# A change to a kernel

A Trainium2 kernel in Tile. Each change is traced through the code before it is run; then its result is given, and at the end why.

## The inputs

From the reference program:

~~~python
D_MODEL = 1024
BATCH = 1
SEQ = 256
DEPTH = 2
N_MIXERS = 2
N_LAYERS_A = (DEPTH + 1) // 2
N_LAYERS_B = DEPTH // 2
EPS = 1e-6
N_MOD = 6
MLA_HEADS = 16
Q_LORA = 512
KV_LORA = 256
QK_NOPE = 64
QK_ROPE = 32
V_HEAD = 64
ROPE_THETA = 10000.0
Q_BLOCK = 128
MASK_VALUE = -1e30
GDN_HEADS = 8
GDN_DK = 128
GDN_DV = 128
CONV_K = 4
CHUNK = 64
D_FF = 2816
N_EXPERTS = 8
TOP_K = 2
D_FF_EXPERT = 1408
MLA_IN = Q_LORA + KV_LORA + QK_ROPE
GDN_QKV = 2 * GDN_HEADS * GDN_DK + GDN_HEADS * GDN_DV
GDN_IN = GDN_QKV + GDN_HEADS * GDN_DV + 2 * GDN_HEADS
kernel_name = 'hybrid_mla_gdn_moe_adaln'
_drawn_inputs = setup_inputs
def setup_inputs(seed: int = 0) -> dict:
    key = jax.random.key(seed)
    ks = iter(jax.random.split(key, 40))
    f32 = jnp.float32
    def nrm(shape, fan_in, scale=1.0):
        return jax.random.normal(next(ks), shape, f32) * (scale * fan_in ** -0.5)
    def gain(shape):
        return 1.0 + 0.05 * jax.random.normal(next(ks), shape, f32)
    D = D_MODEL
    A, Bn = N_LAYERS_A, N_LAYERS_B
    x = jax.random.normal(next(ks), (BATCH, SEQ, D), f32)
    c = jax.random.normal(next(ks), (BATCH, D), f32)
    positions = jnp.broadcast_to(jnp.arange(SEQ, dtype=jnp.int32)[None, :], (BATCH, SEQ))
    dt = jnp.exp(jax.random.uniform(next(ks), (Bn, GDN_HEADS), f32,
                                    minval=jnp.log(0.001), maxval=jnp.log(0.1)))
    return {
        'x': x,
        'c': c,
        'positions': positions,
        'ada_w': nrm((DEPTH, D, N_MOD * D), D, 0.5),
        'ada_b': 0.02 * jax.random.normal(next(ks), (DEPTH, N_MOD * D), f32),
        'norm_mix': gain((DEPTH, D)),
        'norm_ffn': gain((DEPTH, D)),
        'mla_w_in': nrm((A, D, MLA_IN), D),
        'mla_q_norm': gain((A, Q_LORA)),
        'mla_w_qb': nrm((A, Q_LORA, MLA_HEADS * (QK_NOPE + QK_ROPE)), Q_LORA),
        'mla_kv_norm': gain((A, KV_LORA)),
        'mla_w_kvb': nrm((A, KV_LORA, MLA_HEADS * (QK_NOPE + V_HEAD)), KV_LORA),
        'mla_w_out': nrm((A, MLA_HEADS * V_HEAD, D), MLA_HEADS * V_HEAD),
        'ffn_w_gate_up': nrm((A, D, 2 * D_FF), D),
        'ffn_w_down': nrm((A, D_FF, D), D_FF),
        'gdn_w_in': nrm((Bn, D, GDN_IN), D),
        'gdn_conv_w': nrm((Bn, CONV_K, GDN_QKV), CONV_K),
        'gdn_a_log': jnp.log(jax.random.uniform(next(ks), (Bn, GDN_HEADS), f32,
                                                minval=1.0, maxval=16.0)),
        'gdn_dt_bias': dt + jnp.log(-jnp.expm1(-dt)),
        'gdn_out_norm': gain((Bn, GDN_DV)),
        'gdn_w_out': nrm((Bn, GDN_HEADS * GDN_DV, D), GDN_HEADS * GDN_DV),
        'moe_w_router': nrm((Bn, D, N_EXPERTS), D),
        'moe_w_gate_up': nrm((Bn, N_EXPERTS, D, 2 * D_FF_EXPERT), D),
        'moe_w_down': nrm((Bn, N_EXPERTS, D_FF_EXPERT, D), D_FF_EXPERT),
        'final_norm': gain((D,)),
    }
def setup_inputs(seed=0):
    import zlib
    import numpy as np
    out = dict(_drawn_inputs(seed))
    spreads = {}
    factors = {'mla_q_norm': 8.0,
     'mla_kv_norm': 4.982,
     'gdn_a_log': 3.283,
     'gdn_out_norm': 12.73,
     'norm_ffn': 3.283}
    for name, (base, spread) in spreads.items():
        noise = np.random.default_rng([zlib.crc32(name.encode()), seed]).standard_normal(out[name].shape)
        drawn = base * np.exp(spread * noise) if base else spread * noise
        out[name] = __import__('jax').numpy.asarray(drawn.astype(out[name].dtype))
    for name, factor in factors.items():
        out[name] = (out[name] * factor).astype(out[name].dtype)
    return out
~~~

## The kernel

This version passes the check below. Parts that the changes do not touch are left out, as marked.

~~~python
from contextlib import ExitStack
import concourse.bass as bass
import concourse.tile as tile
from concourse import mybir
from concourse._compat import with_exitstack
F32 = mybir.dt.float32
F32R = mybir.dt.float32r
BF16 = mybir.dt.bfloat16
I32 = mybir.dt.int32
AF = mybir.ActivationFunctionType
OP = mybir.AluOpType
AX = mybir.AxisListType
D = 1024
S = 256
ND = 8
# ... lines 16 to 19 left out
AHEAD = 6
# ... lines 21 to 36 left out
def hybrid_kernel(ctx: ExitStack, tc: tile.TileContext, rope_rows, x, c, positions, ada_w, ada_b,
# ... lines 38 to 42 left out
    cst = ctx.enter_context(tc.tile_pool(name="cst", bufs=1))
    wrw = ctx.enter_context(tc.tile_pool(name="wrw", bufs=10))
    hx = ctx.enter_context(tc.tile_pool(name="hx", bufs=1))
# ... lines 46 to 48 left out
    adp = ada_stack.enter_context(tc.tile_pool(name="adp", bufs=2, side="right"))
    phases = []
    banks = {}
    def phase(name, nmm=4):
# ... lines 53 to 55 left out
        banks["pool"] = phases[-1].enter_context(
            tc.tile_pool(name=name + "_ps", bufs=1, space=bass.MemoryType.PSUM, reuse_waits="tile"))
        banks["mm"], banks["acc"] = nmm, 8 - nmm
        return phases[-1].enter_context(tc.tile_pool(name=name, bufs=2, reuse_waits="tile"))
    sm = phase("sm_mla", 3)
    def bigt(shape, dt=F32, name="big", tag=None, bufs=1):
        return sm.tile(shape, dt, name=name, tag=tag or name, bufs=bufs)
    def mm_bank(name="mm"):
        return banks["pool"].tile([128, 512], F32, name=name, tag="mm", bufs=banks["mm"])
    def acc_bank(name="acc"):
        return banks["pool"].tile([128, 512], F32, name=name, tag="acc", bufs=banks["acc"])
    mm = nc.tensor.matmul
# ... lines 68 to 71 left out
    ident = cst.tile([128, 128], F32)
# ... lines 73 to 81 left out
    col_of = {}
# ... lines 83 to 89 left out
        col_of[name] = r0
# ... lines 91 to 100 left out
    cols = cst.tile([128, 39], F32)
    adab = cst.tile([128, 2, 6, 8], F32)
    convw = cst.tile([128, 4, 24], F32)
    csil = cst.tile([128, 8], F32)
    pt = acc_bank("pt")
    nc.tensor.transpose(pt[:, 0:8], crow, ident[:8, :8])
    nc.scalar.activation(csil, pt[:, 0:8], AF.Silu)
    pt = acc_bank("pt")
    nc.tensor.transpose(pt[:, 0:39], rows, ident[:39, :39])
    nc.vector.tensor_copy(cols, pt[:, 0:39])
    pt = acc_bank("pt")
    nc.tensor.transpose(pt[:, 0:96], arow, ident[:96, :96])
    nc.vector.tensor_copy(adab.rearrange("p l m k -> p (l m k)"), pt[:, 0:96])
    nc.tensor.transpose(pt[:, 128:224], vrow, ident[:96, :96])
    nc.vector.tensor_copy(convw.rearrange("p i k -> p (i k)"), pt[:, 128:224])
    def col(name, i):
        return cols[:, col_of[name] + i:col_of[name] + i + 1]
    def wload(srcs, shape, name="w", ring=None):
        raw = (ring or wrw).tile(shape, F32, name=name, tag="w")
        for dst, src in srcs(raw):
            nc.sync.dma_start(dst, src)
        return raw
    nsplit = [0]
    pool_share = [0]
    def half_tiles(shape):
        pool = wsp
        if more_halves:
            more_halves.append(0)
            if len(more_halves) % 6 in (2, 3):
                pool = more_halves[0]
        return pool.tile(shape, F32R, name="whi", tag="hi"), pool.tile(shape, F32R, name="wlo", tag="lo")
    def wsplit(raw, shape, views=None):
        hi, lo = half_tiles(shape)
        nsplit[0] += 1
        eng = nc.gpsimd if pool_share[0] and nsplit[0] % pool_share[0] == 0 else nc.vector
        for rv, dv in views or [(lambda t: t, lambda t: t)]:
            nc.scalar.copy(dv(hi), rv(raw))
            eng.tensor_tensor(dv(lo), rv(raw), dv(hi).bitcast(F32), op=OP.subtract)
        return hi, lo
    def kcols(w, c0, n):
        return w.rearrange("(k p) c -> p k c", p=128)[:, :, c0:c0 + n]
    def wtile(w, c0, n, kpt=4, views=None):
        res = []
        for k0 in range(0, w.shape[0] // 128, kpt):
            raw = wload(lambda t: [(t, kcols(w, c0, n)[:, k0:k0 + kpt])], [128, kpt, n])
            hi, lo = wsplit(raw, [128, kpt, n], views)
            res += [(hi[:, k], lo[:, k]) for k in range(kpt)]
        return res
    def mmw(ps, wk, b, rhi, rlo, first=True, last=True, m=128):
        for k, (h, l) in enumerate(wk):
            mm3(ps, h[:, b:b + m], l[:, b:b + m], rhi[:, k, :], rlo[:, k, :],
                first and k == 0, last and k == len(wk) - 1)
    def mmw2(ps, wk, rhi, rlo):
        n = len(wk)
        for k, (h, l) in enumerate(wk):
            for b in range(2):
                o, c = ps[:, b * S:(b + 1) * S], slice(b * 128, (b + 1) * 128)
                mm(o, lhsT=h[:, c], rhs=rhi[:, k, :], start=k == 0 and b == 0, stop=False, skip_group_check=True)
                mm(o, lhsT=h[:, c], rhs=rlo[:, k, :], start=False, stop=False, skip_group_check=True)
                mm(o, lhsT=l[:, c], rhs=rhi[:, k, :], start=False, stop=k == n - 1, skip_group_check=True)
    def mm3(ps, lhi, llo, rhi, rlo, first, last):
        mm(ps, lhsT=lhi, rhs=rhi, start=first, stop=False)
# ... lines 163 to 189 stand in the diff
        steps = [(v, k) for v in vectors for k in range(8)]
        raws = {}
        def load(i):
            if i < len(steps):
                (layer, m), k = steps[i]
                raws[i] = adp.tile([128, D], F32, name="adaw", tag="w")
                wv = ada_w[layer].rearrange("(k p) c -> p k c", p=128)
                (nc.sync).dma_start(raws[i], wv[:, k, m * D:(m + 1) * D])
        load(0)
        for i, (v, k) in enumerate(steps):
            load(i + 1)
            raw = raws.pop(i)
            if k == 0:
                acc = ada_acc()
            s = csil[:, k:k + 1].to_broadcast([128, D])
            if i % 2 or 24 <= i < 64:
                nc.scalar.activation(raw if k else acc, raw, AF.Copy, scale=csil[:, k:k + 1])
            else:
                nc.gpsimd.tensor_tensor(raw if k else acc, raw, s, op=OP.mult)
            if k:
                nc.gpsimd.tensor_tensor(acc, acc, raw, op=OP.add)
# ... lines 211 to 216 left out
    def pump(n=1):
        for _ in range(n):
            next(pool_ada, None)
            pumped[0] += 1
    def finish_ada(lag=2, bank=None):
        for v in [v for v in done if pumped[0] >= done[v][1] + lag]:
            yield from ada_fin(*v, done.pop(v)[0], bank or mm_bank)
    def ada_dve(layer, m, acc):
        wv = ada_w[layer].rearrange("(k p) c -> p k c", p=128)
        for k in range(8):
            raw = sm.tile([128, D], F32, name="adaw", tag="adaw", bufs=2)
            nc.sync.dma_start(raw, wv[:, k, m * D:(m + 1) * D])
            if k:
                nc.vector.scalar_tensor_tensor(acc, in0=raw, scalar=csil[:, k:k + 1], in1=acc,
                                               op0=OP.mult, op1=OP.add)
            else:
                nc.vector.tensor_scalar(acc, raw, csil[:, 0:1], None, op0=OP.mult)
            yield
    def ada_fin(layer, m, acc, bank=mm_bank):
        ps = bank("ada")
        for j in range(4):
            mm(ps[32 * j:32 * j + 32, :S], lhsT=ones32, rhs=acc[:, j * S:(j + 1) * S], start=True, stop=True,
               tile_position=(0, 32 * j))
        row = adp.tile([128, S], F32, name="adarow", tag="row", bufs=1)
        nc.vector.tensor_copy(row, ps[:, :S])
        yield
        pt = bank("adat")
        for cc in range(2):
            nc.tensor.transpose(pt[:, cc * 128:(cc + 1) * 128], row[:, cc * 128:(cc + 1) * 128], ident)
        nc.vector.tensor_tensor(
            modT[layer, m].rearrange("p (j c) -> p j c", c=2),
            pt[:, :S].rearrange("p (c j r) -> p j c r", c=2, j=4)[:, :, :, 0],
            adab[:, layer, m].rearrange("p (j c) -> p j c", c=2), op=OP.add)
    scl = {(l, w): cst.tile([128, 8], F32, name=f"scl{l}{w}") for l in range(2) for w in range(2)}
    def ada_scale(layer, which):
        name = "nm" if which == 0 else "nf"
        m = 1 if which == 0 else 4
        g = cols[:, col_of[name] + 8 * layer:col_of[name] + 8 * layer + 8]
        nc.vector.scalar_tensor_tensor(scl[layer, which][:, :], in0=modT[layer, m][:, :], scalar=1.0,
                                       in1=g, op0=OP.add, op1=OP.mult)
    def rsqrt(r, x, n):
# ... lines 258 to 261 left out
        for _ in range(3):
# ... lines 263 to 265 left out
    def rsqrt_pool(r, x, t):
        ri = r.bitcast(I32)
        nc.gpsimd.tensor_scalar(ri, x.bitcast(I32), -0.5, float(0x5f3759df), op0=OP.mult, op1=OP.add)
        for _ in range(3):
# ... lines 270 to 273 left out
    def square_x(d):
        q = sm.tile([128, S], F32, name="sq", tag="sq", bufs=4)
        nc.scalar.activation(q, xT[:, d, :], AF.Square)
        return q
    class Squares:
        def __init__(self, n, bank):
            self.n, self.i, self.ps = n, 0, bank("ss")
        def add(self, q):
            for t in range(2):
                mm(self.ps[:, t:t + 1], lhsT=q[:, t * 128:(t + 1) * 128], rhs=ones32[:, 0:1],
                   start=self.i == 0 and t == 0, stop=self.i == self.n - 1, skip_group_check=True)
            self.i += 1
        def add_x(self, d):
            self.add(square_x(d))
        def rstd(self, n):
            xe = cst.tile([128, 2], F32, name="xe2", tag="xe2", bufs=2)
            r = cst.tile([128, 2], F32, name="r2", tag="r2", bufs=2)
            nc.vector.tensor_scalar(xe, self.ps[:, 0:2], 1.0 / n, EPS, op0=OP.mult, op1=OP.add)
            rsqrt(r, xe, 2)
            return r
# ... lines 294 to 317 stand in the diff
            p = mm_bank("dump")
            for t in range(2):
                nc.tensor.transpose(p[:, t * 128:(t + 1) * 128], xT[:, i, t * 128:(t + 1) * 128], ident)
            o = sm.tile([128, S], F32, name="dumpo", tag="sq", bufs=4)
            nc.vector.tensor_copy(o, p[:, :S])
            nc.sync.dma_start(out.rearrange("o (t p) d -> p (o t) d", p=128)[:, :, i * 128:(i + 1) * 128],
                              o.rearrange("p (t f) -> p t f", t=2))
    class Flow:
        def __init__(self, slabs, uses, on_pool, live):
            self.slabs, self.uses, self.on_pool, self.live = slabs, uses, on_pool, live
# ... lines 328 to 333 stand in the diff
            while self.loads < min(upto + 1, len(self.slabs)):
                src, shape, _ = self.slabs[self.loads]
                self.raw[self.loads] = wload(src if callable(src) else lambda t: [(t, src)], shape)
                self.loads += 1
        def split(self, now):
            i = self.splits
            self.load(i)
            _, shape, views = self.slabs[i]
            raw = self.raw.pop(i)
            hi, lo = half_tiles(shape)
            eng = nc.gpsimd if self.on_pool(i) else nc.vector
            vs = views or [(lambda t: t, lambda t: t)]
            for rv, dv in vs:
                nc.scalar.copy(dv(hi), rv(raw))
            def sub():
                if self.low.pop(i, None):
                    for rv, dv in vs:
                        eng.tensor_tensor(dv(lo), rv(raw), dv(hi).bitcast(F32), op=OP.subtract)
            self.low[i] = sub
            if now:
                sub()
            else:
                self.later(1, sub)
            self.slab[i] = [(hi[:, k], lo[:, k]) for k in range(shape[1])]
            self.splits += 1
        def tick(self):
            self.slot += 1
            for fn in self.due.pop(self.slot, ()):
                fn()
        def begin(self):
            self.u += 1
            self.tick()
            for i in self.uses[self.u]:
                while self.splits <= i:
                    self.split(True)
# ... lines 369 to 378 stand in the diff
                got = next(g, "end")
                if got == "end":
                    self.sides.remove(g)
                elif got != "free":
                    live += 1
                if live == self.live:
                    break
        def idle(self):
            self.tick()
            self.advance()
        def drain(self):
            while self.sides or self.due:
                self.idle()
    OUT_USES = [(t,) for t in range(4) for _ in range(2)] + [(4 + t,) for t in range(4)] * 2
    def out_slabs(w):
        return [(kcols(w, t * 256, 256)[:, k0:k0 + 4], [128, 4, 256], None) for k0 in (0, 4) for t in range(4)]
    def out_proj(flow, s0, hi, lo, gate, ready, before_last, blocks):
        bank = [mm_bank("res") for _ in range(3)]
        def rows(j, t, ks):
            while not all(k in ready for k in ks):
                flow.idle()
            flow.begin()
            for k in ks:
                h, l = flow.slab[s0 + j][k % 4]
                for b in range(2):
                    o, c = bank[t][:, b * S:(b + 1) * S], slice(b * 128, (b + 1) * 128)
                    mm(o, lhsT=h[:, c], rhs=hi[:, k, :], start=k == 0 and b == 0, stop=False, skip_group_check=True)
                    mm(o, lhsT=h[:, c], rhs=lo[:, k, :], start=False, stop=False, skip_group_check=True)
                    mm(o, lhsT=l[:, c], rhs=hi[:, k, :], start=False, stop=k == 7, skip_group_check=True)
            flow.advance()
        for t in range(4):
            if t == 3:
                bank.append(acc_bank("res"))
# ... lines 412 to 420 left out
        for t in range(4):
            rows(4 + t, t, (6, 7))
            for b in range(2):
                d = 2 * t + b
                nc.vector.scalar_tensor_tensor(xT[:, d, :], in0=bank[t][:, b * S:(b + 1) * S],
                                               scalar=gate[:, d:d + 1], in1=xT[:, d, :], op0=OP.mult, op1=OP.add)
# ... lines 427 to 431 left out
    ang = sm.tile([128, S], F32, name="ang", tag="nt")
    nn = sm.tile([128, S], F32, name="nn", tag="nt")
# ... lines 434 to 437 left out
    for sft in (20, 10, 0):
        nc.vector.tensor_scalar(nn, ang, 1.0 / (2 * math.pi * 2 ** sft), MAGIC, op0=OP.mult, op1=OP.add)
        nc.vector.tensor_scalar(nn, nn, MAGIC, None, op0=OP.subtract)
# ... lines 441 to 445 left out
    nc.gpsimd.affine_select(out=upper, in_=upper, pattern=[[1, 128]], base=-1, channel_multiplier=-1,
                            compare_op=OP.is_ge, fill=0.0)
    halfpi = cst.tile([128, 1], F32)
    nc.vector.memset(halfpi, math.pi / 2)
    cosT = sm.tile([128, S], F32, name="cosT", bufs=1)
    sinT = sm.tile([128, S], F32, name="sinT", bufs=1)
# ... lines 452 to 459 stand in the diff
        for b in range(2):
            for t in range(2):
                nc.tensor.transpose(p[:, b * S + t * 128:b * S + (t + 1) * 128],
                                    xtok[:, t, (d + b) * 128:(d + b + 1) * 128], ident)
# ... lines 464 to 470 stand in the diff
    lat_l = bigt([128, 6, S], F32R, "lat_l")
    KT = [bigt([128, 8, S], name=f"KT{i}") for i in range(2)]
    QT = [bigt([128, 8, S], name=f"QT{i}") for i in range(2)]
    V = bigt([128, 2, D], name="V")
    identb = sm.tile([128, 128], BF16, name="identb", bufs=1)
    nc.vector.tensor_copy(identb, ident)
    maskb = sm.tile([128, 128], BF16, name="maskb", bufs=1)
    nc.gpsimd.memset(maskb, 0.0)
    nc.gpsimd.affine_select(out=maskb, in_=maskb, pattern=[[-1, 128]], base=0, channel_multiplier=1,
                            compare_op=OP.is_ge, fill=-1e30)
    VIEW_KV = [(lambda a, s=s: a.rearrange("p k (h e) -> p k h e", e=128)[:, :, :, s * 64:s * 64 + 64],
                lambda a, s=s: a.rearrange("p k (s h e) -> p k s h e", s=2, e=64)[:, :, s]) for s in range(2)]
# ... lines 483 to 493 stand in the diff
        t, i = int(name[1]), len(slabs)
        at[name] = i
        if name[0] == "k":
            slabs.append((kcols(w_kvb, t * 512, 512), [128, 2, 512], VIEW_KV))
            uses += [(i,)] * 2
        else:
            slabs += [(kcols(w_qb, t * 384, 384)[:, k0:k0 + 2], [128, 2, 384], VIEW_Q) for k0 in (0, 2)]
            uses += [(i, i + 1)] * 3
# ... lines 502 to 510 stand in the diff
    q3 = slice(96, 128)
    kr = sm.tile([128, S], F32, name="kr", bufs=1)
    def latent(i, gname, j, ps):
# ... lines 514 to 522 stand in the diff
            ks = sm.tile([128, S], F32, name="ks", tag="nt", bufs=2)
            nc.vector.stream_shuffle(ks[q3, :], kr[q3, :], swap)
            nc.vector.tensor_tensor(kr[q3, :], kr[q3, :], cosT[q3, :], op=OP.mult)
            nc.vector.tensor_tensor(ks[q3, :], ks[q3, :], sinT[q3, :], op=OP.mult)
            nc.vector.tensor_tensor(kr[q3, :], kr[q3, :], ks[q3, :], op=OP.add)
        flow.later(1, turn)
        flow.later(2, lambda: nc.scalar.copy(KT[0][64:96, :, :], kr[q3, None, :].to_broadcast([32, 8, S])))
        flow.later(6, lambda: nc.scalar.copy(KT[1][64:96, :, :], kr[q3, None, :].to_broadcast([32, 8, S])))
    def latent_rms(name, first, nblk, n):
        sq = Squares(nblk, acc_bank)
        for i in range(first, first + nblk):
            sq.add(lsq[i])
        yield
        rt = sq.rstd(n)
        yield
        yield
        rb = in_rows(rt, acc_bank)
        r = sm.tile([128, S], F32, name=name, bufs=1)
        nc.scalar.copy(r, rb)
        rms[name] = r, rt
    heads, ready = {}, set()
    scale = (NOPE + ROPE) ** -0.5
    OTh = hx.tile([128, 8, S], F32R, name="OTh", tag="hhi")
    OTl = hx.tile([128, 8, S], F32R, name="OTl", tag="hlo")
    def attend(hp):
        scs, Ps, PTs, sts = [], [], [], []
        for s in range(2):
            h = 2 * hp + s
            Q, K = QT[h // 8][0:96, h % 8, :], KT[h // 8][0:96, h % 8, :]
            ps = acc_bank("sc")
            scs.append(ps)
            mm(ps[:, 0:128], lhsT=Q[:, 0:128], rhs=K[:, 0:128], start=True, stop=True, skip_group_check=True)
            mm(ps[:, 128:384], lhsT=Q[:, 128:256], rhs=K, start=False, stop=True, skip_group_check=True)
            mm(ps.rearrange("p (a b) -> p a b", b=128)[:, 0:3:2, :], lhsT=identb,
               rhs=maskb[:, None, :].to_broadcast([128, 2, 128]), start=False, stop=True, skip_group_check=True)
        for s in range(2):
            ps = scs[s]
            st = sm.tile([128, 6], F32, name="st", tag="st", bufs=6)
            sts.append(st)
# ... lines 562 to 565 left out
        for s in range(2):
            P = sm.tile([128, 384], F32, name="P", tag="P", bufs=5)
            Ps.append(P)
            for u, c in enumerate((slice(0, 128), slice(128, 384))):
                nc.scalar.activation(P[:, c], scs[s][:, c], AF.Exp, bias=sts[s][:, 2 + u:3 + u], scale=scale,
# ... lines 571 to 574 left out
        for s in range(2):
            for u, c in enumerate((slice(0, 128), slice(128, 384))):
                nc.vector.tensor_scalar(Ps[s][:, c], Ps[s][:, c], sts[s][:, u:u + 1], None, op0=OP.mult)
        yield
        for s in range(2):
            pt = acc_bank("pT")
            for i in range(3):
                nc.tensor.transpose(pt[:, i * 128:(i + 1) * 128], Ps[s][:, i * 128:(i + 1) * 128], ident)
            PT = sm.tile([128, 384], F32, name="PT", tag="PT", bufs=3)
            nc.scalar.copy(PT, pt[:, 0:384])
            PTs.append(PT)
        yield
        po = acc_bank("po")
        for u, (r, c) in enumerate(((slice(0, 256), slice(0, 256)), (slice(256, 384), slice(128, 256)))):
            for s in range(2):
                h = 2 * hp + s
                mm(po[64 * s:64 * s + 64, c], lhsT=V[:, u, h * 64:(h + 1) * 64], rhs=PTs[s][:, r],
                   start=u == 0, stop=True, tile_position=(0, 64 * s), skip_group_check=True)
        nc.scalar.copy(OTh[:, hp, :], po[:, :S])
        yield
        nc.vector.tensor_tensor(OTl[:, hp, :], po[:, :S], OTh[:, hp, :].bitcast(F32), op=OP.subtract)
        ready.add(hp)
    def keys(t, ps):
        for hp in range(2):
            for s in range(2):
                h = 4 * t + 2 * hp + s
                nc.vector.tensor_tensor(KT[h // 8][0:64, h % 8, :], ps[64 * s:64 * s + 64, hp * S:(hp + 1) * S],
                                        rms["rkv"][0][64 * s:64 * s + 64, :], op=OP.mult)
    def values(t, ps):
        for tb in range(2):
            nc.scalar.activation(V[:, tb, t * 256:(t + 1) * 256], ps[:, tb * S:(tb + 1) * S], AF.Copy,
                                 scale=rms["rkv"][1][:, tb:tb + 1])
    def rotary_queries(t, ps):
        qr = sm.tile([128, S], F32, name="qr", tag="nt", bufs=2)
        qs = sm.tile([128, S], F32, name="qs", tag="sq", bufs=4)
        nc.vector.tensor_tensor(qr, ps[:, :S], rms["rq"][0], op=OP.mult)
        nc.vector.stream_shuffle(qs, qr, swap)
        nc.vector.tensor_tensor(qr, qr, cosT, op=OP.mult)
        nc.vector.tensor_tensor(qs, qs, sinT, op=OP.mult)
        nc.vector.tensor_tensor(qr, qr, qs, op=OP.add)
        def put():
            for j in range(4):
                h = 4 * t + j
                nc.scalar.copy(QT[h // 8][64:96, h % 8, :], qr[32 * j:32 * j + 32, :])
            flow.sides.extend([attend(2 * t), attend(2 * t + 1)])
        flow.later(3, put)
    def queries(t, hp, ps):
        for s in range(2):
# ... lines 623 to 660 stand in the diff
                    for k in range(2):
                        vh, vl = wk[k][0][:, 256:512], wk[k][1][:, 256:512]
                        mm(o, lhsT=kvh[:, k, c], rhs=vh, start=k == 0, stop=False)
# ... lines 664 to 683 stand in the diff
    def before_ffn():
        while done or pumped[0] < 24:
            pump()
            list(finish_ada(0, acc_bank))
        ada_scale(0, 1)
        sqm.append(Squares(ND, acc_bank))
# ... lines 690 to 697 left out
    for i, _ in enumerate(mla()):
        if i > 1 and i % 5 < 3 and pumped[0] < 24:
            pump()
        if fin is None and done:
            fin = finish_ada(4, acc_bank)
# ... lines 703 to 705 left out
    sqx = sqm[0]
    if stop == 1:
        return dump()
    phases.pop().close()
    gc_stack = ctx.enter_context(ExitStack())
    gc = gc_stack.enter_context(tc.tile_pool(name="gc", bufs=1, reuse_waits="tile"))
    sm = phase("sm_ffn")
# ... lines 713 to 734 left out
    for q in range(4):
        r = slice(32 * q + 8, 32 * q + 16)
# ... lines 737 to 741 left out
        pt = mm_bank("pt")
# ... lines 743 to 746 left out
        same = {}
# ... lines 748 to 763 left out
    slabs, gu_at, down_at = [], {}, {}
# ... lines 765 to 771 left out
    uses = [(i,) for i in range(len(slabs))]
    flow = Flow(slabs, uses, lambda i: i < 2, 3)
# ... lines 774 to 776 left out
    hhi, hlo = norm(0, 1, sqx, mm_bank)
# ... lines 778 to 807 left out
    def ffn():
        rest = ada_rest()
        for f in range(NF):
            ps = mm_bank("gu")
            for g in range(2):
                flow.begin()
                for k in range(4):
                    h, l = flow.slab[gu_at[f] + g][k]
                    rh, rl = hhi[:, 4 * g + k, :], hlo[:, 4 * g + k, :]
                    for b in range(2):
                        o, c = ps[:, b * S:(b + 1) * S], slice(b * 128, (b + 1) * 128)
                        mm(o, lhsT=h[:, c], rhs=rh, start=k == 0 and g == 0 and b == 0, stop=False,
                           skip_group_check=True)
# ... lines 821 to 855 left out
    for i, _ in enumerate(ffn()):
# ... lines 857 to 864 left out
    sqx = sqm[0]
    if stop == 2:
        return dump()
    sm = phase("sm_gdn", 3)
    hhi, hlo = norm(1, 0, sqx, acc_bank)
# ... lines 870 to 875 left out
        return sm.tile([128, S], F32, name=name, tag="sq", bufs=4)
# ... lines 877 to 880 left out
        nc.scalar.activation(ge, ba, AF.Abs, bias=dta[:, 0:1])
        yield
        pt = acc_bank("bt")
# ... lines 884 to 912 left out
        pt = acc_bank("Lt")
# ... lines 914 to 926 left out
    def bmm(lhs, rhs):
        ps = acc_bank("inv")
        for i in range(4):
            for r, at in halves:
                mm(ps[r, i * 64:(i + 1) * 64], lhsT=lhs[r, i, :], rhs=rhs[r, i, :], start=True, stop=True,
                   tile_position=at)
# ... lines 933 to 935 left out
    def chain(hp):
        qk = qks[hp]
        while decay_gen[0] in flow.sides:
# ... lines 939 to 945 left out
        for s in range(2):
            sq = sm.tile([128, 2, S], F32, name="sqq", tag="W")
# ... lines 948 to 1055 left out
        W = sm.tile([128, 2, 2, 128], F32, name="Wv", tag="Wv")
        sS = sm.tile([128, 2, 128], F32, name="sS", tag="sS", bufs=1)
        lo, hi_ = slice(0, 64), slice(64, 128)
# ... lines 1059 to 1085 left out
        ps = acc_bank("o")
# ... lines 1087 to 1112 left out
        while hp not in zts:
            yield "free"
        pt = acc_bank("ot")
# ... lines 1116 to 1119 left out
        nc.vector.scalar_tensor_tensor(og, in0=pt.rearrange("p (s c) -> p s c", s=2), scalar=col("on", 0),
                                       in1=zts[hp], op0=OP.mult, op1=OP.mult)
# ... lines 1122 to 1131 left out
    slabs, uses = [], []
# ... lines 1133 to 1143 left out
    flow = Flow(slabs, uses, lambda i: i < 3 or i % 8 == 1, LIVE)
    def conv(dst, ps, i, done):
        cv = sm.tile([128, S], F32, name="cv", tag="cv", bufs=2)
        nc.scalar.activation(cv, ps[:, :S], AF.Copy, scale=convw[:, 3, i:i + 1])
        def taps():
            for j in range(3):
                sh = 3 - j
# ... lines 1151 to 1170 left out
    def main():
        n = 0
        for kind, p in PROJ:
# ... lines 1174 to 1178 left out
            for b in range(2):
                ps = mm_bank("pj")
                for g in range(2):
                    flow.begin()
                    mmw(ps[:, :S], flow.slab[n + g], b * 128, hhi[:, 4 * g:], hlo[:, 4 * g:], first=g == 0,
                        last=g == 1)
# ... lines 1185 to 1197 left out
    def before_moe():
# ... lines 1199 to 1201 left out
        pb = acc_bank("wrb")
# ... lines 1203 to 1213 left out
    def tokens(t):
        if t < 4:
            raw = gu_load(0, 2 * t, 0, 256)
            hi, lo = half_tiles([128, 2, 2, 256])
# ... lines 1218 to 1234 left out
        pt = acc_bank("xt")
# ... lines 1236 to 1245 left out
            q = sm.tile([128, S], F32, name="sq", tag="sq", bufs=4)
# ... lines 1247 to 1257 left out
    for i, _ in enumerate(main()):
# ... lines 1259 to 1276 left out
    ss = rt("ss", (128, 2))
    rx = rt("rx", (128, 2))
    nc.vector.reduce_sum(ss, ssq, axis=AX.X)
# ... lines 1280 to 1287 left out
    nc.vector.tensor_tensor(rxl, rx, rxh.bitcast(F32), op=OP.subtract)
# ... lines 1289 to 1309 left out
    ps = acc_bank("pos")
# ... lines 1311 to 1320 left out
    more_halves.append(ctx.enter_context(tc.tile_pool(name="wsp2", bufs=2, reuse_waits="tile")))
    sm = phase("sm_moe", 5)
    pool_share[0] = 0
    cmb2 = sm.tile([128, 2, NE, 2], F32R, name="cmb2", bufs=1)
    slot = sm.tile([128, 128], F32, name="slot", bufs=1)
    nc.gpsimd.iota(slot, pattern=[[1, 128]], base=0, channel_multiplier=0, allow_small_or_imprecise_dtypes=True)
    identr = sm.tile([128, 128], F32R, name="identr", bufs=1)
    nc.scalar.copy(identr, ident)
    for k0 in (0, 2):
        raw = gu_load(0, k0, 256, 256)
        hi, lo = half_tiles([128, 2, 2, 256])
        nc.scalar.copy(hi, raw)
        nc.gpsimd.tensor_tensor(lo, raw, hi.bitcast(F32), op=OP.subtract)
        pre.append((hi, lo))
    def routed():
        pt = acc_bank("tot")
# ... lines 1337 to 1347 left out
        nc.vector.tensor_tensor(comb, comb, w2.to_broadcast([128, 2, NE]), op=OP.mult)
        nc.vector.tensor_tensor(oh0, oh0, w1.to_broadcast([128, 2, NE]), op=OP.mult)
# ... lines 1350 to 1353 left out
    def experts(base, between):
# ... lines 1355 to 1360 left out
        def place(p, eng):
# ... lines 1362 to 1378 left out
        def gather(p, share=False):
            XH = bigt([128, 8, S], F32R, "XH", bufs=2)
# ... lines 1381 to 1445 left out
        def expert(e, XH, XL, more):
            sl = slice((e % 2) * 128, (e % 2) * 128 + 128)
            for c0, n in GROUPS:
                ps = mm_bank("gu")
                for k0 in range(0, 8, 2):
                    hi, lo = pre.pop(0) if pre else wsplit(gu_load(e, k0, c0, n), [128, 2, 2, n])
                    for k in range(2):
                        h, l = (a[:, k].rearrange("p g c -> p (g c)") for a in (hi, lo))
                        kk = k0 + k
# ... lines 1455 to 1490 left out
    load = nc.values_load(mosti, min_val=0, max_val=S)
# ... lines 1492 to 1497 left out
    fn = bigt([128, D], F32, "fn", tag="XH", bufs=2)
    nc.sync.dma_start(fn, bass.AP(tensor=final_norm.tensor, offset=final_norm.offset, ap=[[0, 128], [1, D]]))
# ... lines 1500 to 1535 left out
def kernel(**inputs):
# ... lines 1537 to 1545 left out
    args.append(nc.dram_tensor("rope_rows_dram", rr.shape, _mybir.dt.from_np(rr.dtype), kind="ExternalInput").ap())
    for name in _INS:
        a = _np.ascontiguousarray(inputs[name])
        arrays[f"in_{name}_dram"] = a
        args.append(nc.dram_tensor(f"in_{name}_dram", a.shape, _mybir.dt.from_np(a.dtype), kind="ExternalInput").ap())
    for i, (shape, dtype) in enumerate(_OUTS):
        dt = _mybir.dt.from_np(_np.dtype(dtype))
        args.append(nc.dram_tensor(f"out_{i}_dram", shape, dt, kind="ExternalOutput").ap())
# ... lines 1554 to 1557 left out
~~~

## The check

Each version is built for the chip and then run in the instruction-level simulator with its race detector on. The run must end, and the outputs must be finite and agree with the reference within bounds. A version can fail by a data race, a semaphore race, a deadlock, NaN or inf, wrong values, a read of memory that it has not written, or a refusal by the build. The simulator fills memory that was never written with NaN and refuses most reads of bytes that still belong to an earlier tile. Tile gives a tile its slot at its first write; tiles of one tag take their slots in the order in which the code first writes them, while other ready work may be reordered; a deadlock over slots is found when the kernel is built. The race detector takes semaphore waits and drains, with what follows from them, as order. Queue order serves between TensorE's matmuls and transposes, except in the row-tile case below; on another engine it does not order a compute instruction's write after an earlier compute instruction's read, whatever the distance. It also counts as data races, when nothing orders them, two engines on one PSUM bank and 32-partition quadrant, reads included; two matmuls from different row tiles of one tiling mode into one bank and quadrant; and two Pool instructions in which different Q7 cores both read or both write the same 16 partitions, the cores being counted from each operand's start partition. A wait on an engine's compute instruction covers its earlier compute instructions. Most reads of SBUF or PSUM bytes last written under another tensor's name are refused, padding included.

## Change 1, to the kernel above

~~~diff
--- before.py
+++ after.py
@@ -163,27 +163,6 @@
         mm(ps, lhsT=lhi, rhs=rlo, start=False, stop=False)
         mm(ps, lhsT=llo, rhs=rhi, start=False, stop=last)
     modT = {(l, m): cst.tile([128, 8], F32, name=f"mod{l}{m}") for l in range(2) for m in range(6)}
-    def ada_pe(layer, m, hold=False):
-        ps = mm_bank("ada")
-        wv = ada_w[layer].rearrange("(k p) c -> p k c", p=128)
-        for k in range(8):
-            if hold and k >= 6:
-                raw = adp.tile([128, D], F32, name="adaw", tag="w")
-                nc.sync.dma_start(raw, wv[:, k, m * D:(m + 1) * D])
-            else:
-                raw = wload(lambda t: [(t, wv[:, k, m * D:(m + 1) * D])], [128, D])
-            for j in range(4):
-                mm(ps[32 * j:32 * j + 32, :S], lhsT=csil[:, k:k + 1].to_broadcast([128, 32]),
-                   rhs=raw[:, j * S:(j + 1) * S], start=k == 0, stop=k == 7, tile_position=(0, 32 * j))
-        row = adp.tile([128, S], F32, name="adarow", tag="row", bufs=1)
-        nc.vector.tensor_copy(row, ps[:, :S])
-        pt = mm_bank("adat")
-        for cc in range(2):
-            nc.tensor.transpose(pt[:, cc * 128:(cc + 1) * 128], row[:, cc * 128:(cc + 1) * 128], ident)
-        nc.vector.tensor_tensor(
-            modT[layer, m].rearrange("p (j c) -> p j c", c=2),
-            pt[:, :S].rearrange("p (c j r) -> p j c r", c=2, j=4)[:, :, :, 0],
-            adab[:, layer, m].rearrange("p (j c) -> p j c", c=2), op=OP.add)
     def ada_acc():
         return adp.tile([128, D], F32, name="adacc", tag="acc", bufs=2)
     def ada_pool(vectors):
@@ -294,24 +273,24 @@
     def in_rows(r, bank):
         pb = bank("rb")
         for t in range(2):
-            mm(pb[:, t * 128:(t + 1) * 128], lhsT=r[:, t:t + 1].to_broadcast([128, 128]), rhs=ident,
-               start=True, stop=True)
+            nc.tensor.transpose(pb[:, t * 128:(t + 1) * 128], r[:, t:t + 1].to_broadcast([128, 128]), ident)
         return pb[:, :S]
     xT = cst.tile([128, ND, S], F32)
+    def norm_block(layer, which, i, r, hi, lo):
+        t = sm.tile([128, S], F32, name="nt", tag="sq", bufs=4)
+        sh = modT[layer, 3 * which][:, i:i + 1]
+        nc.vector.scalar_tensor_tensor(t, in0=xT[:, i, :], scalar=scl[layer, which][:, i:i + 1],
+                                       in1=r, op0=OP.mult, op1=OP.mult)
+        nc.scalar.activation(hi[:, i, :], t, AF.Identity, bias=sh)
+        nc.vector.scalar_tensor_tensor(lo[:, i, :], in0=t, scalar=sh, in1=hi[:, i, :].bitcast(F32),
+                                       op0=OP.add, op1=OP.subtract)
     def norm(layer, which, sq, bank):
         with tc.high_priority():
             r = in_rows(sq.rstd(D), bank)
         hi = hx.tile([128, ND, S], F32R, name="hhi", tag="hhi")
         lo = hx.tile([128, ND, S], F32R, name="hlo", tag="hlo")
-        m = 0 if which == 0 else 3
         for i in range(ND):
-            t = sm.tile([128, S], F32, name="nt", tag="sq", bufs=4)
-            sh = modT[layer, m][:, i:i + 1]
-            nc.vector.scalar_tensor_tensor(t, in0=xT[:, i, :], scalar=scl[layer, which][:, i:i + 1],
-                                           in1=r, op0=OP.mult, op1=OP.mult)
-            nc.scalar.activation(hi[:, i, :], t, AF.Identity, bias=sh)
-            nc.vector.scalar_tensor_tensor(lo[:, i, :], in0=t, scalar=sh, in1=hi[:, i, :].bitcast(F32),
-                                           op0=OP.add, op1=OP.subtract)
+            norm_block(layer, which, i, r, hi, lo)
         return hi, lo
     def dump():
         for i in range(ND):
@@ -328,6 +307,7 @@
             self.last = {i: u for u, need in enumerate(uses) for i in need}
             self.raw, self.slab, self.low, self.due, self.sides = {}, {}, {}, {}, []
             self.u, self.slot, self.loads, self.splits, self.top = -1, 0, 0, 0, 0
+            self.far, self.ahead = 3, AHEAD
         def later(self, n, fn):
             self.due.setdefault(self.slot + n, []).append(fn)
         def load(self, upto):
@@ -369,10 +349,10 @@
                 if i in self.low:
                     self.low[i]()
                 self.top = max(self.top, i)
-            while (self.splits < len(self.slabs) and self.splits <= self.top + 3
+            while (self.splits < len(self.slabs) and self.splits <= self.top + self.far
                    and (self.splits < 4 or self.last[self.splits - 4] < self.u)):
                 self.split(False)
-            self.load(self.top + AHEAD)
+            self.load(self.top + self.ahead)
         def advance(self):
             live = 0
             for g in list(self.sides):
@@ -452,8 +432,6 @@
     nc.scalar.activation(sinT, ang, AF.Sin, scale=rr[:, 1:2])
     nc.vector.scalar_tensor_tensor(nn, in0=ang, scalar=-1.0, in1=ang, op0=OP.mult, op1=OP.max)
     nc.scalar.activation(cosT, nn, AF.Sin, bias=halfpi, scale=-1.0)
-    ada_pe(0, 0)
-    ada_pe(0, 1, hold=True)
     sqx = Squares(ND, acc_bank)
     for d in range(0, ND, 2):
         p = acc_bank("xt")
@@ -464,7 +442,6 @@
         nc.vector.tensor_copy(xT[:, d:d + 2, :].rearrange("p a t -> p (a t)"), p)
         sqx.add_x(d)
         sqx.add_x(d + 1)
-    ada_scale(0, 0)
     swap = [(i + 16) % 32 for i in range(32)]
     w_in, w_kvb, w_qb = mla_w_in[0], mla_w_kvb[0], mla_w_qb[0]
     lat_h = bigt([128, 6, S], F32R, "lat_h")
@@ -483,11 +460,10 @@
     VIEW_Q = [(lambda a, e0=e0, e1=e1: a.rearrange("p k (h e) -> p k h e", e=96)[:, :, :, e0:e1],
                lambda a, e0=e0, e1=e1: a[:, :, 4 * e0:4 * e1].rearrange("p k (h e) -> p k h e", h=4))
               for e0, e1 in ((0, 64), (64, 96))]
-    slabs = [(kcols(w_in, 512, 128), [128, 8, 128], None)]
-    slabs += [(kcols(w_in, 640, 160)[:, k0:k0 + 4], [128, 4, 160], None) for k0 in (0, 4)]
-    slabs += [(kcols(w_in, 256 * t, 256)[:, k0:k0 + 4], [128, 4, 256], None) for t in range(2) for k0 in (0, 4)]
-    BLOCKS = [((0,), 0), ((1, 2), 0), ((1, 2), 32), ((3, 4), 0), ((3, 4), 128), ((5, 6), 0), ((5, 6), 128)]
-    uses = [(ss[0] if len(ss) == 1 else ss[g],) for ss, _ in BLOCKS for g in range(2)]
+    slabs, uses = [], []
+    for i in range(4):
+        slabs += [(kcols(w_in, c0, n)[:, 2 * i:2 * i + 2], [128, 2, n], None) for c0, n in ((512, 288), (0, 512))]
+        uses += [(2 * i,), (2 * i + 1,)]
     GROUPS_T = ("k0", "k1", "q0", "q1", "k2", "q2", "k3", "q3")
     at = {}
     for name in GROUPS_T:
@@ -502,9 +478,49 @@
     s_out = len(slabs)
     slabs += out_slabs(mla_w_out[0])
     uses += [tuple(s_out + i for i in u) for u in OUT_USES]
-    flow = Flow(slabs, uses, lambda i: i < 3, 3)
-    flow.load(AHEAD)
-    hhi, hlo = norm(0, 0, sqx, acc_bank)
+    flow = Flow(slabs, uses, lambda i: i < 8, 3)
+    flow.far = flow.ahead = 0
+    hhi = hx.tile([128, ND, S], F32R, name="hhi", tag="hhi")
+    hlo = hx.tile([128, ND, S], F32R, name="hlo", tag="hlo")
+    rx = sm.tile([128, S], F32, name="rx", bufs=1)
+    with tc.high_priority():
+        nc.scalar.copy(rx, in_rows(sqx.rstd(D), acc_bank))
+    ada_raw, loads = {}, []
+    def ada_load(i, h, m):
+        wv = ada_w[0].rearrange("(k p) c -> p k c", p=128)[:, 4 * h:4 * h + 4, m * D + i * S:m * D + (i + 1) * S]
+        if (i, h) == (3, 1):
+            raw = adp.tile([128, D], F32, name="adaw", tag="w").rearrange("p (k c) -> p k c", k=4)
+            nc.sync.dma_start(raw, wv)
+        else:
+            raw = wload(lambda t: [(t, wv)], [128, 4, S])
+        ada_raw[i, h, m] = raw
+    for i in range(4):
+        loads += [lambda j=j: flow.load(j) for j in (2 * i, 2 * i + 1)]
+        loads += [lambda i=i, h=h, m=m: ada_load(i, h, m) for h in range(2) for m in range(2)]
+    def load_to(n):
+        while 24 - len(loads) < n:
+            loads.pop(0)()
+    def ada_half(i, h, ps):
+        for k in range(4):
+            for m in range(2):
+                kk = 4 * h + k
+                mm(ps[64 * m:64 * m + 64, :S], lhsT=csil[:, kk:kk + 1].to_broadcast([128, 64]),
+                   rhs=ada_raw[i, h, m][:, k, :], start=kk == 0, stop=kk == 7, tile_position=(0, 64 * m))
+    def ada_quarter(i, ps):
+        row = adp.tile([128, S], F32, name="adarow", tag="row", bufs=1)
+        nc.vector.tensor_copy(row, ps[:, :S])
+        for cc in range(2):
+            nc.tensor.transpose(ps[:, S + cc * 128:S + (cc + 1) * 128], row[:, cc * 128:(cc + 1) * 128], ident)
+        c = slice(2 * i, 2 * i + 2)
+        for m in (1, 0):
+            nc.vector.tensor_tensor(modT[0, m][:, c], ps[:, S:].rearrange("p (c m r) -> p m c r", c=2, m=2)[:, m, :, 0],
+                                    adab[:, 0, m, c], op=OP.add)
+            if m == 1:
+                g = cols[:, col_of["nm"] + 2 * i:col_of["nm"] + 2 * i + 2]
+                nc.vector.scalar_tensor_tensor(scl[0, 0][:, c], in0=modT[0, 1][:, c], scalar=1.0, in1=g,
+                                               op0=OP.add, op1=OP.mult)
+        for k in range(2 * i, 2 * i + 2):
+            norm_block(0, 0, k, rx, hhi, hlo)
     order = ctx.enter_context(ExitStack())
     order.enter_context(tc.manual_schedule(engines=MANUAL))
     lsq, rms = {}, {}
@@ -514,9 +530,8 @@
         lsq[i] = sm.tile([128, S], F32, name="lsq", tag="lsq", bufs=4)
         nc.scalar.activation(lsq[i], ps[:, :S], AF.Square)
         nc.scalar.activation(lat_h[:, i, :], ps[:, :S], AF.Copy, scale=col(gname, j))
-        flow.later(1, lambda: nc.vector.scalar_tensor_tensor(
-            lat_l[:, i, :], in0=ps[:, :S], scalar=col(gname, j), in1=lat_h[:, i, :].bitcast(F32),
-            op0=OP.mult, op1=OP.subtract))
+        nc.vector.scalar_tensor_tensor(lat_l[:, i, :], in0=ps[:, :S], scalar=col(gname, j),
+                                       in1=lat_h[:, i, :].bitcast(F32), op0=OP.mult, op1=OP.subtract)
     def rotary_key(ps):
         nc.scalar.copy(kr[q3, :], ps[q3, :S])
         def turn():
@@ -623,38 +638,75 @@
             h = 4 * t + 2 * hp + s
             nc.vector.tensor_tensor(QT[h // 8][0:64, h % 8, :], ps[64 * s:64 * s + 64, hp * S:(hp + 1) * S],
                                     rms["rq"][0][64 * s:64 * s + 64, :], op=OP.mult)
+    waiting = [0]
+    def when(key, fn):
+        def retry():
+            if key in rms:
+                waiting[0] -= 1
+                fn()
+            else:
+                flow.later(1, retry)
+        waiting[0] += 1
+        flow.later(1, retry)
+    def room(name):
+        while waiting[0] > 2:
+            flow.idle()
+        return mm_bank(name)
     def mla():
-        for n, (ss, c0) in enumerate(BLOCKS):
-            ps = mm_bank("lat")
-            for g in range(2):
-                flow.begin()
-                sl = flow.slab[ss[0]][4 * g:4 * g + 4] if len(ss) == 1 else flow.slab[ss[g]]
-                mmw(ps[:, :S], sl, c0, hhi[:, 4 * g:], hlo[:, 4 * g:], first=g == 0, last=g == 1)
-                flow.advance()
-                yield
-            if n < 2:
-                flow.later(1, lambda n=n, ps=ps: latent(n, "kvn", n, ps))
-            elif n == 2:
-                flow.later(1, lambda ps=ps: rotary_key(ps))
-            else:
-                flow.later(1, lambda n=n, ps=ps: latent(n - 1, "qn", n - 3, ps))
-            if n == 1:
-                flow.later(3, lambda: flow.sides.append(latent_rms("rkv", 0, 2, 256)))
-            if n == 6:
-                flow.later(2, lambda: flow.sides.append(latent_rms("rq", 2, 4, 512)))
+        lat = [acc_bank("lat")] + [mm_bank("lat") for _ in range(3)]
+        place = {"kv": [(lat[0], 0), (lat[0], 1), (lat[1], 0)],
+                 "q": [(lat[1], 1), (lat[2], 0), (lat[2], 1), (lat[3], 0)]}
+        def latents(i, which):
+            flow.begin()
+            for k, (h, l) in enumerate(flow.slab[2 * i + (which == "q")]):
+                kk = 2 * i + k
+                rh, rl = hhi[:, kk, :], hlo[:, kk, :]
+                for j, (bank, b) in enumerate(place[which]):
+                    o = bank[:, b * S:(b + 1) * S]
+                    c = slice(160, 288) if which == "kv" and j == 2 else slice(j * 128, (j + 1) * 128)
+                    mm(o, lhsT=h[:, c], rhs=rh, start=kk == 0 and b == 0, stop=False, skip_group_check=True)
+                    mm(o, lhsT=h[:, c], rhs=rl, start=False, stop=False, skip_group_check=True)
+                    mm(o, lhsT=l[:, c], rhs=rh, start=False, stop=kk == 7, skip_group_check=True)
+            flow.advance()
+        load_to(10)
+        for i in range(4):
+            for j in (2 * i, 2 * i + 1):
+                flow.split(True)
+            load_to(min(24, 12 + 6 * i))
+            ps = acc_bank("ada")
+            for h in range(2):
+                ada_half(i, h, ps)
+                load_to(min(24, 14 + 6 * i + 2 * h))
+                if i:
+                    latents(i - 1, ("kv", "q")[h])
+            if i == 2:
+                flow.far, flow.ahead = 3, AHEAD
+            ada_quarter(i, ps)
+        def out_of(which, j):
+            bank, b = place[which][j]
+            return bank[:, b * S:(b + 1) * S]
+        latents(3, "kv")
+        yield
+        flow.later(1, lambda: [latent(n, "kvn", n, out_of("kv", n)) for n in range(2)])
+        flow.later(1, lambda: flow.sides.append(latent_rms("rkv", 0, 2, 256)))
+        latents(3, "q")
+        yield
+        flow.later(1, lambda: [latent(n, "qn", n - 2, out_of("q", n - 2)) for n in range(2, 6)])
+        flow.later(1, lambda: rotary_key(out_of("kv", 2)))
+        flow.later(2, lambda: flow.sides.append(latent_rms("rq", 2, 4, 512)))
         kvh, kvl, qh, ql = lat_h[:, 0:2], lat_l[:, 0:2], lat_h[:, 2:6], lat_l[:, 2:6]
         for name in GROUPS_T:
             t, i = int(name[1]), at[name]
             if name[0] == "k":
-                ps = mm_bank("k")
+                ps = room("k")
                 flow.begin()
                 wk = flow.slab[i]
                 for hp in range(2):
                     mmw(ps[:, hp * S:(hp + 1) * S], wk, hp * 128, kvh, kvl)
                 flow.advance()
-                flow.later(1, lambda t=t, ps=ps: keys(t, ps))
+                when("rkv", lambda t=t, ps=ps: keys(t, ps))
                 yield
-                ps = mm_bank("v")
+                ps = room("v")
                 flow.begin()
                 for tb in range(2):
                     o, c = ps[:, tb * S:(tb + 1) * S], slice(tb * 128, (tb + 1) * 128)
@@ -664,20 +716,20 @@
                         mm(o, lhsT=kvl[:, k, c], rhs=vh, start=False, stop=False)
                         mm(o, lhsT=kvh[:, k, c], rhs=vl, start=False, stop=k == 1)
                 flow.advance()
-                flow.later(1, lambda t=t, ps=ps: values(t, ps))
+                when("rkv", lambda t=t, ps=ps: values(t, ps))
                 yield
             else:
                 for u in range(3):
-                    ps = mm_bank("qr") if u == 0 else ps if u == 2 else mm_bank("q")
+                    ps = room("qr") if u == 0 else ps if u == 2 else room("q")
                     flow.begin()
                     wk = flow.slab[i] + flow.slab[i + 1]
                     o = ps[:, :S] if u == 0 else ps[:, (u - 1) * S:u * S]
                     mmw(o, wk, 256 if u == 0 else (u - 1) * 128, qh, ql)
                     flow.advance()
                     if u == 0:
-                        flow.later(1, lambda t=t, ps=ps: rotary_queries(t, ps))
+                        when("rq", lambda t=t, ps=ps: rotary_queries(t, ps))
                     elif u == 2:
-                        flow.later(1, lambda t=t, ps=ps: [queries(t, hp, ps) for hp in range(2)])
+                        when("rq", lambda t=t, ps=ps: [queries(t, hp, ps) for hp in range(2)])
                     yield
         yield from out_proj(flow, s_out, OTh, OTl, modT[0, 2], ready, before_ffn, ffn_squares)
     sqm = []
~~~

### Trace

1. The hunks in order.
 - `ada_pe` is removed (mm banks, `adp` tags "w" and "row").
 - `in_rows` uses `transpose` in place of a matmul, and `norm_block` is factored out (tag "sq").
 - `Flow` gains `far` and `ahead`.
 - The `ada_pe` and `ada_scale(0, 0)` calls go.
 - The first seven slabs become eight, [128,2,288] and [128,2,512], with new `uses`.
 - New: tile `rx` (1 KiB per partition), `ada_load`, `ada_half`, `ada_quarter`, and `hhi`/`hlo` allocated early.
 - `latent` does its low part at once.
 - `mla` holds all latents in four banks (one acc, three mm) and gains `when` and `room`.

2. `in_rows`. `r[:, t:t+1].to_broadcast([128,128])` is the stationary side with `ident` moving. The result is in.T @ identity, so out[j,p] = r[p], as before. Output and input are both F32. The Trainium skill (PSUM) says that a transpose overwrites and clears the bank's bits but not its data, so the t=1 write leaves columns 0..127 intact. Nothing accumulates in that bank. Closed.

3. `norm_block`. `3 * which` gives 0 or 3, equal to the old `m`. `in1` is PSUM for the later norms and SBUF `rx` for the first, so there is at most one PSUM input. `rx` is written in full by `nc.scalar.copy(rx, in_rows(...))` before any use. The later `rx = rt(...)` rebinds the name only after `mla` has finished.

4. Slab columns. kv slab: `kcols(w_in, 512, 288)` covers 512..799. Blocks 0 and 1 are 0:128 and 128:256. Block 2 is `slice(160, 288)`, columns 672..799, so rope (768..799) lands on partitions 96..127, which `rotary_key` reads as `q3`. The old offset 32 in a slab starting at 640 gave the same columns. The q slab has four blocks of 128. Rows: slab pair i holds k = 2i, 2i+1, and `kk = 2 * i + k` picks the matching `hhi` row.

5. Raw ring, 10 slots in `wrw`. `loads` has 24 entries, six per i: two slabs, then four ada pieces. Entries 23 and 24 (i=3, h=1) go to `adp`.
 - i=0: `load_to(10)` fills ten slots. Splits 0 and 1 consume entries 1 and 2, then `load_to(12)`. `ada_half(0,0)` consumes 3 and 4, then 14; `ada_half(0,1)` consumes 5 and 6, then 16.
 - i=1: splits consume 7 and 8, then 18; then 20 and 22 follow the two halves, so all of 1..12 are consumed.
 - i=2: splits consume 13 and 14, then `load_to(24)` adds only the two `adp` tiles.
 - i=3: splits 6 and 7 consume 19 and 20, and `ada_half(3,0)` consumes 21 and 22. `latents(2,"kv")` then loads slabs 8..10 into freed slots.
 Every load follows, in program order, the readers that free its slot. No cycle arises.

6. Could the two `adp` "w" tiles collide with `pool_ada`, which uses the same two slots? The printed loop pumps only for `i > 1`, after `mla` has yielded from past `ada_half(3,1)`. Lines 690 to 697 are left out; no printed line pumps earlier. On the printed lines both slots are free at i=2.

7. Half tiles. The rule `self.last[self.splits - 4] < self.u` implies four live slabs. Explicit splits at i=2 (slabs 4,5) reuse 0,1, read by `latents(0,·)` at i=1. At i=3, 6,7 reuse 2,3, read at i=2. With `far = 0`, `begin` splits nothing: splits=4 against top=0 or 1, then 6 against 2 or 3. After `far = 3`, `latents(2,"kv")` has top=4 and splits=8, and 8 <= 7 is false. `latents(2,"q")` has top=5, and 8 <= 8 with last[4]=4 < 5, so slab 8 takes slab 4's slot after its use. Counter u runs 0..7 over the latents, matching `uses`.

8. `ada_half`. Outputs are partitions 0..63 and 64..127 at columns 0:256, `tile_position=(0, 64 * m)`, all K=128. These are column tiles on different quadrants, so neither `start` clears the other's bits, and no row tiles differ. csil[:, kk] pairs with row block 4h+k of `ada_w`.

9. `ada_quarter`. Does writing `ps[:, S:]` while `ps[:, :S]` is read collide? The transposes read `row`, which DVE writes from `ps[:, :S]`, so they wait for that read. Index: transposed column cc*128 + 64m + r matches `"p (c m r) -> p m c r"` with r=64, and element r=0 is a copy of modulation value m at 256i+128cc+p, column 2i+cc. `adab[:, 0, m, c]` is [128,2], as is the output. m=1 feeds `scl` before m=0, and both precede `norm_block`. `row` has one slot, released by the two transposes before the next quarter.

10. Latent banks and bits. `start=kk == 0 and b == 0`. lat[0]: kv0 clears, kv1 overwrites on clear bits. lat[1]: kv2 clears in the "kv" call, and q0 (b=1) first writes in the later "q" call on clear bits. lat[2]: q1 clears, q2 follows. lat[3]: q3 clears. No second `start` falls on a bank with an open group. The three mm banks are all held; is "k" first written too early? k0's `begin` ticks first and emits `latent` 2..5 and `rotary_key`, the readers of lat[1..3], before its matmuls. No hang there.

11. lsq has 4 slots for 6 tiles. Call `latents(3,"kv")` slot s. At s+1 the tick emits latents 0 and 1; the advance in `latents(3,"q")` emits the squares reading lsq[0], lsq[1]. At s+2 latents 2..5 are written, and slots 0 and 1 already have their readers emitted. rq's squares start at s+3, after all four.

12. `when` and `room`. rkv steps run at advances s+1, s+2, s+3 and s+4, where `rms["rkv"]` is set. k0 "k" runs at s+2, "v" at s+3, k1 "k" at s+4, making `waiting` 3 on three banks. `room("v")` idles: tick s+5 finds the key and emits keys(0), values(0), keys(1). A bank is free before v is written. rq is set at s+6. q0 starts at s+7: rotary at s+8, queries at s+10, `put` at s+11, so attend reads a complete QT. KT's rope rows are copied at s+4 and s+8, before the first attend.

13. acc banks: five. lat[0] takes one from i=1 until s+1; `ada`, "ss" and "rb" rotate through the other four, each with readers emitted before the next quarter. `OTh` takes tag "hhi" with one slot; its first write in `attend` comes after `latents(3,"q")`, the last reader.

14. Fewer yields (22 before `out_proj` against 34) mean fewer pumps: i = 2,5,6,7,10,11,12,15,16,17,20,21 is 12. Is the gate modT[0, 2] still written before use? `before_ffn` pumps until 24 and finishes what is in `done`. A `fin` generator stopped at its inner yield would have to resume before the gate is read. Lines 412 to 420 and 703 to 705 decide that and are left out; printed lines show no fault.

15. The growth is `rx`, 1 KiB; the total cannot be formed. The new raw and half tiles are at most 4 KiB, as before.

16. No certain fault was found. The riskiest new access is the write of bank "k" over one of lat[1..3], closed by `flow.begin()`, which emits the latent readers before the matmuls. Residual risk lies in the half-finished `fin`, an early pump on an unseen line, and space. The forecast is a pass.

Verdict before the run: it passes the check (chance of passing: 82 in 100).

### Result

The version passed the check.

## Why change 1 passed

A near version deadlocked:

~~~text
DeadlockException: Deadlock detected!
Tile adaw_870 (needed by I-871, InstDMACopy from kernel.py::176) is waiting for a slot of tag 'w' of pool 'adp' (bufs=2); all of that tag's slots are held by adaw_726, adaw_842.
Tile k_681 (needed by I-707, InstMatmult from kernel.py::162) is waiting for a slot of tag 'mm' of pool 'sm_mla_ps' (bufs=3); all of that tag's slots are held by lat_266, lat_267, lat_268.
Tile lsq_692 (needed by I-693, InstActivation from kernel.py::531) is waiting for a slot of tag 'lsq' (without tag= or offset=, a tile's tag is its name) of pool 'sm_mla' (bufs=4); all of that tag's slots are held by lsq_643, lsq_647, lsq_684, lsq_688.
[cut]
~~~

From that version to this one:

~~~diff
--- before.py
+++ after.py
@@ -689,7 +689,7 @@
         yield
         flow.later(1, lambda: [latent(n, "kvn", n, out_of("kv", n)) for n in range(2)])
+        flow.later(1, lambda: flow.sides.append(latent_rms("rkv", 0, 2, 256)))
         latents(3, "q")
         yield
-        flow.sides.append(latent_rms("rkv", 0, 2, 256))
         flow.later(1, lambda: [latent(n, "qn", n - 2, out_of("q", n - 2)) for n in range(2, 6)])
         flow.later(1, lambda: rotary_key(out_of("kv", 2)))
~~~

The narrow place is the `lsq` ring: `bufs=4` against six tiles. In the passing version `flow.later(1, lambda: flow.sides.append(latent_rms("rkv", 0, 2, 256)))` is registered behind the latent callback. The tick in `latents(3, "q")` emits latents 0 and 1 and appends the side, and that call's `flow.advance()` emits the `Squares` matmuls reading both. The next `begin` emits latents 2 to 5, so the last two `lsq` tiles reuse slots whose readers already stand in the code.

The near version appended the side after that advance. The `begin` of "k" then wrote four more `lsq` tiles before any `Squares` matmul existed. The message fits: `lsq_692` waits while `lsq_643`, `lsq_647`, `lsq_684` and `lsq_688` hold all four slots. `k_681` waits on `lat_266` to `lat_268`. Their later readers stand behind the stuck Square, and the squares that would free the slots come behind the "k" matmuls in TensorE's order, which is likely fixed by `tc.manual_schedule(engines=MANUAL)`. The `adaw_870` wait is likely a consequence.

The deciding rule comes from the code and the message: on an engine whose order is fixed, the readers that free a slot must be issued before that engine's work that waits, even indirectly, on that slot's next writer.

On a chip. No chip run of this version is shown, and a pass in the simulator leaves that open.

The trace in hindsight. The forecast was right. Step 11 decided it: it counts four slots for six tiles and places the first squares in the advance of `latents(3,"q")`, exactly what the near version lacked.

Step 16 is false where it calls bank "k" over one of lat[1..3] "closed by `flow.begin()`, which emits the latent readers before the matmuls". The near version has that same order and deadlocked on `k_681`; the bank is freed only because the rkv squares are issued one call earlier. Step 10's "No hang there" gives the same insufficient reason and needs step 11. Step 2 misreports the Trainium skill (PSUM): the rule that a transpose never accumulates and always clears the bank's bits is stated there for elements of 1 or 2 bytes, and these are F32. Its result stands because the two transposes write disjoint columns and nothing accumulates in that bank.

Recounted and sound: 24 loads with 22 in `wrw`, 22 yields against 34, 12 pumps, `waiting` 3. Step 7's four live half tiles, step 6's pumping and step 14's `fin` rested on left-out lines; the pass settles these and the space doubt for the simulator.

To carry over. When a change batches producers into a ring with fewer slots than tiles, check that the consumers freeing the first slots are issued before any matmul in the same fixed order that waits on the batch's readers. With deferred callbacks, count the tick and the advance separately.
